# A change to a kernel

A Trainium2 kernel in raw Bass. Each change is traced through the code before it is run; then its result is given, and at the end why.

## The inputs

From the reference program:

~~~python
D_MODEL = 1024
BATCH = 1
SEQ = 512
DEPTH = 2
DEC_BATCH = 8
DEC_SEQ = 4
PAST_LEN = 4096
PAGE_SIZE = 128
HEAD_DIM = 64
GROUP_W = D_MODEL // 4
N_GH = GROUP_W // HEAD_DIM
D_MIX = 4 * GROUP_W
N_MEM = 256
XA_HEADS = 4
XA_HEAD_DIM = D_MODEL // XA_HEADS
D_FF = 4 * D_MODEL
CONV_W = 4
RGLRU_C = 8.0
RW_DECAY_RANK = D_MODEL // 16
RW_A_RANK = D_MODEL // 16
RW_GATE_RANK = D_MODEL // 8
RWKV_W = 3 * GROUP_W + RW_DECAY_RANK + RW_A_RANK + RW_GATE_RANK
MLSTM_W = 4 * GROUP_W + 2 * N_GH
RET_W = 4 * GROUP_W
RGLRU_W = 2 * GROUP_W
N_IN = MLSTM_W + RET_W + RGLRU_W + RWKV_W
CHUNK = 64
ROPE_BASE = 10000.0
ALPHA = (2.0 * DEPTH) ** 0.25
BETA = (8.0 * DEPTH) ** -0.25
LN_EPS = 1e-5
HEAD_EPS = 1e-6
RWKV_GN_EPS = 64e-5
kernel_name = 'hymba_mlstm_retnet_rglru_rwkv7_decoder_step'
F32 = jnp.float32
~~~

The reference program's inputs, by name, type and shape:

~~~text
x_prompt: float32 [1, 512, 1024]
x_sample: float32 [8, 4, 1024]
state_mlstm_C: float32 [2, 8, 4, 64, 64]
state_mlstm_n: float32 [2, 8, 4, 64]
state_mlstm_m: float32 [2, 8, 4]
state_ret: float32 [2, 8, 4, 64, 64]
state_rglru_h: float32 [2, 8, 256]
state_rglru_conv: float32 [2, 8, 3, 256]
state_rwkv_S: float32 [2, 8, 4, 64, 64]
state_rwkv_shift: float32 [2, 8, 1024]
cache_mem_k: float32 [2, 8, 256, 4, 256]
cache_mem_v: float32 [2, 8, 256, 4, 256]
mem_prompt: float32 [1, 256, 1024]
ln_in_g: float32 [1024]
ln_in_b: float32 [1024]
w_in: float32 [2, 1024, 3592]
mlstm_b_i: float32 [2, 4]
mlstm_b_f: float32 [2, 4]
mlstm_g: float32 [2, 256]
ret_g: float32 [2, 256]
conv_w: float32 [2, 4, 256]
conv_b: float32 [2, 256]
rg_w_a: float32 [2, 4, 64, 64]
rg_b_a: float32 [2, 256]
rg_w_x: float32 [2, 4, 64, 64]
rg_b_x: float32 [2, 256]
rg_lam: float32 [2, 256]
rwkv_mu: float32 [2, 1024]
rwkv_w0: float32 [2, 256]
rwkv_w2: float32 [2, 64, 256]
rwkv_a0: float32 [2, 256]
rwkv_a2: float32 [2, 64, 256]
rwkv_g2: float32 [2, 128, 256]
rwkv_k_k: float32 [2, 256]
rwkv_k_a: float32 [2, 256]
rwkv_r_k: float32 [2, 4, 64]
rwkv_lnx_g: float32 [2, 256]
rwkv_lnx_b: float32 [2, 256]
w_out: float32 [2, 1024, 1024]
ln1_g: float32 [2, 1024]
ln1_b: float32 [2, 1024]
xa_wq: float32 [2, 1024, 1024]
xa_wk: float32 [2, 1024, 1024]
xa_wv: float32 [2, 1024, 1024]
xa_wo: float32 [2, 1024, 1024]
ln2_g: float32 [2, 1024]
ln2_b: float32 [2, 1024]
w_up: float32 [2, 1024, 4096]
w_down: float32 [2, 4096, 1024]
ln3_g: float32 [2, 1024]
ln3_b: float32 [2, 1024]
~~~

## The kernel

This version passes the check below. Parts that the changes do not touch are left out, as marked.

~~~python
from contextlib import ExitStack
import concourse.bass as bass
from concourse import mybir
F32 = mybir.dt.float32
ALU = mybir.AluOpType
ACT = mybir.ActivationFunctionType
AX = mybir.AxisListType
P = 128
D = 1024
KC = D // P
DEPTH = 2
SEQ = 512
NB = 8
TS = 4
NS = NB * TS
NT = SEQ + NS
H = 4
HD = 64
FF = 4 * D
FC = FF // P
NMEM = 256
W512 = 512
# ... lines 23 to 27 left out
QSCALE = HD ** -0.5
# ... lines 29 to 37 left out
SLABS_IN = [(2056, 16), (2568, 20), (3080, 24), (0, 0), (512, 4), (1032, 8), (1544, 12)]
# ... lines 39 to 46 left out
def constants():
# ... lines 48 to 74 left out
    ds = np.zeros((P, H, NS))
# ... lines 76 to 79 left out
    hp = 2 * np.arange(2)[None, :] + (p // 64)[:, None]
# ... lines 81 to 94 left out
    sp = np.zeros((P, 2, P))
    sg = np.zeros((P, H, P))
    for h in range(H):
        for pr in range(2):
# ... lines 99 to 115 left out
    table, at, n = [], {}, 0
# ... lines 117 to 131 left out
    def up(self, ins, name, by=1):
        ins.then_inc(self[name], by)
        self.count[name] += by
        return self.count[name]
# ... lines 136 to 140 left out
        self.sig, self.psum = sig, psum
# ... lines 142 to 145 left out
    def begin(self, pe, key, b):
        assert key not in self.turn, key
        if self.uses[b]:
            pe.wait_ge(self.sig[f"free{b}"], self.uses[b])
        self.uses[b] += 1
        self.turn[key] = (b, self.uses[b])
        return self.psum[:, b, :]
    def filled(self, ins, key):
        ins.then_inc(self.sig[f"full{self.turn[key][0]}"], 1)
    def take(self, eng, key):
        b, n = self.turn[key]
        eng.wait_ge(self.sig[f"full{b}"], n)
        return self.psum[:, b, :]
    def give(self, ins, key):
        ins.then_inc(self.sig[f"free{self.turn[key][0]}"], 1)
    def given(self, eng, key):
        b, n = self.turn[key]
        eng.wait_ge(self.sig[f"free{b}"], n)
def build(nc, A, O, table, where):
    with ExitStack() as ctx:
        def sb(name, cols):
            return ctx.enter_context(nc.sbuf_tensor(name, [P, cols], F32))
        con = sb("con", table.shape[1])
        big = sb("big", 32 * NT)
# ... lines 170 to 172 left out
        tmp = sb("tmp", TMP)
        sm = sb("sm", 96)
        psum = ctx.enter_context(nc.psum_tensor("psum", [P, 8, 512], F32))
# ... lines 176 to 181 left out
        def cols(t, at, *shape):
            n = 1
            for s in shape:
                n *= s
            v = t[:, at:at + n]
            if len(shape) == 2:
                v = v.rearrange("p (a b) -> p a b", a=shape[0])
            if len(shape) == 3:
                v = v.rearrange("p (a b c) -> p a b c", a=shape[0], b=shape[1])
            if len(shape) == 4:
                v = v.rearrange("p (a b c d) -> p a b c d", a=shape[0], b=shape[1], c=shape[2])
            return v
# ... lines 194 to 199 left out
        xk = cols(xtok, 0, 5, D)
        wring = cols(ring, 0, 2, KC, W512)
# ... lines 202 to 204 left out
        ident = const("ident")
        lnp = cols(tmp, 0, 2, D)
        yp = O["y_prompt"].rearrange("a (t p) d -> p (a t) d", p=P)
        ys = O["y_sample"].rearrange("b t d -> (b t) d")
# ... lines 209 to 217 left out
        def ln_scalar(s, sig, i, T):
            n = TILES[T][1]
            s.wait_ge(sig["ln_var"], 5 * i + T + 1)
            r = rstd[:n, T:T + 1]
            s.wait_ge(sig["s"], sig.up(s.activation(r, mv[:n, T, 1:2], ACT.Ln, bias=const("eps")[:n, 3:4]), "s"))
            sig.up(s.activation(r, r, ACT.Exp, scale=-0.5), "ln_rstd")
        def ln_pool(g, sig, i, T):
            n = TILES[T][1]
            x = xk[:n, T, :]
            if T == 0:
                g.wait_ge(sig["ln_param"], 32 * (i + 1))
            g.wait_ge(sig["ln_norm"], 5 * i + T + 1)
            g.wait_ge(sig["g"], sig.up(g.tensor_tensor(x, x, lnp[:n, 0, :], ALU.mult), "g"))
            sig.up(g.tensor_tensor(x, x, lnp[:n, 1, :], ALU.add), "ln_done")
        def turn_x_tensor(pe, bk, sig, i, T, banks):
            t0, n = TILES[T]
            pe.wait_ge(sig["ln_done"], 5 * i + T + 1)
# ... lines 235 to 239 left out
        def turn_x_scalar(s, bk, sig, i, T):
            t0, n = TILES[T]
            for g in range(2):
                ps = bk.take(s, ("xT", i, T, g)).rearrange("p (c t) -> p c t", c=4)
                bk.give(s.activation(xTv[:, 4 * g:4 * g + 4, t0:t0 + n], ps[:, :, :n], ACT.Copy), ("xT", i, T, g))
# ... lines 245 to 247 left out
        s0 = Signals(nc, ctx, "in_")
        b0 = Banks(s0, psum)
        with nc.Block() as block:
            @block.tensor
            def _(pe):
                pe.wait_ge(s0["con"], 16)
                for T in range(5):
                    turn_x_tensor(pe, b0, s0, 0, T, (2 * (T % 2), 2 * (T % 2) + 1))
            @block.scalar
            def _(s):
                s.wait_ge(s0["con"], 16)
                for T in range(5):
                    ln_scalar(s, s0, 0, T)
                for T in range(5):
                    turn_x_scalar(s, b0, s0, 0, T)
            @block.vector
            def _(v):
                v.wait_ge(s0["x"], 32)
                for T in range(5):
                    ln_vector(v, s0, 0, T)
            @block.gpsimd
            def _(g):
                for T in range(5):
# ... lines 271 to 284 stand in the diff
        bk = Banks(sig, psum)
        with nc.Fori(0, DEPTH) as l:
            N_ROW_DMAS = len(ROWS) + 2
            N_SMALL_W = 11
            N_OUT1 = []
            def slab_read(sp, n):
                if n < 7:
                    bk.take(sp, ("z", SLABS_IN[n][1] + 3, 1))
                elif n < 9:
                    bk.take(sp, ("wout", 4, n - 7))
                elif n < 13:
                    bk.take(sp, ("kv", n - 9, 1))
                elif n < 15:
                    bk.take(sp, ("q", 4 * (n - 13) + 3, 1))
                elif n < 17:
                    bk.take(sp, ("wo", 4, n - 15))
                elif n < 25:
                    bk.take(sp, ("up", 4 * (n - 17) + 3, 1))
                elif (n - 25) % 4 == 3:
                    bk.take(sp, ("down", (n - 25) // 4, 4))
                else:
                    sp.wait_ge(sig["downread"], n - 25 + 1 - (n - 25) // 4)
            def out_slab(sp, n):
                if n < 9:
                    name, r, c = "w_out", 0, n - 7
                elif n < 13:
                    name, r, c = ("xa_wk", "xa_wv")[(n - 9) // 2], 0, (n - 9) % 2
                elif n < 15:
                    name, r, c = "xa_wq", 0, n - 13
                elif n < 17:
                    name, r, c = "xa_wo", 0, n - 15
                elif n < 25:
                    name, r, c = "w_up", 0, n - 17
                else:
                    name, r, c = "w_down", (n - 25) % 4, (n - 25) // 4
                slab_read(sp, n - 2)
                sp.dma_start(wring[:, n % 2], A[name][bass.ds(l, 1), r * D:(r + 1) * D, c * W512:(c + 1) * W512]
                             .rearrange("a (c p) n -> p (a c) n", p=P)).then_inc(sig[f"slab{n % 2}"], 16)
# ... lines 323 to 342 left out
            lamc = cols(tmp, region("tmp", 6), 3, 2)
# ... lines 344 to 347 left out
            SsT = cols(tmp, region("tmp", 1024), 2, NB, HD)
# ... lines 349 to 409 left out
            def slab_pe(pe, n):
                pe.wait_ge(sig[f"slab{n % 2}"], 16 * (n // 2 + 1))
                return wring[:, n % 2, :, :]
            def after(eng, ins, name):
                eng.wait_ge(sig[name], sig.up(ins, name))
# ... lines 415 to 423 left out
            def x_product(pe, key, bank, lhsT_list):
                product(pe, key, bank, lambda k: xTv[:, k, :], lhsT_list)
# ... lines 426 to 431 left out
            SPARE = [(n, SLABS_IN[n][1] + i, half, k) for n in (4, 5, 6) for i in range(4) for half in range(2) for k in range(KC)]
# ... lines 433 to 436 left out
            def spare_products(pe, point, count, banks):
                at = HALF_DONE.get("at", 0)
                for n, f, half, k in SPARE[at:at + count]:
                    if k == 0 and half == 0 and f == SLABS_IN[n][1]:
                        slab_pe(pe, n)
                    c = HALVES[half][1]
                    if k == 0:
                        bk.begin(pe, ("z", f, half), banks[half])
                    ps = psum[:, bk.turn[("z", f, half)][0], :c.stop - c.start]
                    i = f - SLABS_IN[n][1]
                    ins = pe.matmul(ps, wring[:, n % 2, k, i * P:(i + 1) * P], xTv[:, k, c], start=(k == 0), stop=(k == KC - 1))
                    if k == KC - 1:
                        bk.filled(ins, ("z", f, half))
                HALF_DONE["at"] = min(at + count, len(SPARE))
                HALF_DONE[point] = HALF_DONE["at"] // KC
            def finish_half(pe, point, banks, upto=0):
                at = HALF_DONE["at"]
                spare_products(pe, point, max(-at % KC, KC * upto - at), banks)
# ... lines 455 to 460 stand in the diff
                    ps = bk.begin(pe, ("prow2",), 5)
                    bk.filled(pe.transpose(ps[:, :64], prow2[:64, :], ident[:64, :64]), ("prow2",))
                    pe.wait_ge(sig["Sraw"], 16 * NB)
                    for pr in range(2):
                        ps = bk.begin(pe, ("SsT", pr), 6 + pr).rearrange("p (b c) -> p b c", b=4)
# ... lines 466 to 477 stand in the diff
                    for g in range(2):
                        for f in range(2):
                            product(pe, ("rg", g, f), f, lambda k: X1[:, f, :], [wax[:, g, f, :]])
                    gemm(2)
                    gemm(3)
# ... lines 483 to 490 left out
                    x_product(pe, ("gates",), 0, [wgate[:, k, 0:36] for k in range(KC)])
# ... lines 492 to 503 left out
                    for T in range(5):
# ... lines 505 to 556 left out
                        if T < 4:
# ... lines 558 to 571 left out
                            for cc in range(2):
                                c0 = cc * 64
# ... lines 574 to 783 left out
                def _(v):
# ... lines 785 to 795 left out
                    lam = pc[:, row["rg_lam"]]
                    sig.up(stt(lamc[:, 0, :], lam, -1.0, lam, ALU.mult, ALU.max), "lam")
                    one(ts(lamc[:, 1, :], lam, -1.0, 0.0, ALU.mult, ALU.max))
                    v.wait_ge(sig["lamln"], 1)
# ... lines 800 to 900 left out
                    for T in range(5):
# ... lines 902 to 927 left out
                        if T < 4:
                            bk.given(v, ("UV", T))
                            for cc in range(2):
                                c0, cn = 64 * cc, 2 * T + cc
# ... lines 932 to 1025 left out
                    for pre in ("A", "B"):
# ... lines 1027 to 1035 left out
                        for T in range(5):
# ... lines 1037 to 1091 left out
                            else:
# ... lines 1093 to 1109 left out
                                if pre == "A":
# ... lines 1111 to 1115 left out
                                    sig.up(v.memset(sm[:, 84:85], 0.0), "oc2")
                                bk.given(v, (pre + "nd", T))
                                sig.up(v.memset(sm[:, 85:86], 0.0), pre + "h")
# ... lines 1119 to 1126 left out
                        sig.up(ins, "y" + pre)
                    bk.take(v, ("orow2",))
                    bk.give(v.tensor_copy(orow2[:36, :], psum[:36, 6, :P]), ("orow2",))
# ... lines 1130 to 1141 stand in the diff
                            for half, c in HALVES:
                                z_half(f, half, c)
                    def z_half(f, half, c):
                        fn = ACT.Sigmoid if f in (6, 7) else ACT.Silu if f in (14, 15) else ACT.Copy
                        scale = QSCALE if f in (2, 3, 10, 11) else 1.0
                        ps = bk.take(s, ("z", f, half))
                        bk.give(act(z(f)[:, c], ps[:, 0:c.stop - c.start], fn, scale=scale), ("z", f, half))
                    def spare_tiles(point):
                        while spare_read[0] < HALF_DONE[point]:
                            n, f, half, _ = SPARE[KC * spare_read[0]]
                            z_half(f, half, HALVES[half][1])
                            spare_read[0] += 1
                    spare_read = [0]
# ... lines 1155 to 1160 stand in the diff
                    for g in range(2):
                        for f in range(2):
                            both(("rg", g, f), (X2, X4)[g][:, f, :], ACT.Sigmoid, bias=prm(("rg_b_a", "rg_b_x")[g], f))
                    s.wait_ge(sig["gg3"], 1)
                    sig.up(act(T28, T28, ACT.Sigmoid), "gg4")
                    s.wait_ge(sig["lamc"], 1)
                    for f in range(2):
                        act(X5[:, f, :], X2[:, f, :], ACT.Exp, scale=lamc[:, 2, f:f + 1])
                    for f in range(2):
                        sig.up(act(X2[:, f, :], X2[:, f, :], ACT.Tanh, scale=lamc[:, 1, f:f + 1]), "ga")
                    z_tiles(2)
                    s.wait_ge(sig["t1"], 1)
                    after(s, act(X1, X1, ACT.Ln), "s")
                    sig.up(act(X1, X1, ACT.Exp, scale=0.5), "sq1")
# ... lines 1175 to 1259 left out
                    for q in range(2):
                        for pr in range(2):
                            both(("bcA", q, pr), (X2, X4)[q][:, pr, :], ACT.Copy)
                    for T in range(5):
                        n = TILES[T][1]
                        bk.given(s, ("AG", T))
                        sig.up(act(Em[:n, :, :n], Em[:n, :, :n], ACT.Exp), "AE")
# ... lines 1267 to 1272 left out
                    norm("B", z(ZQ_B, 2), X4, 0)
                @block.gpsimd
                def _(g):
                    def done(ins, name="g"):
                        after(g, ins, name)
# ... lines 1278 to 1283 stand in the diff
                            z_wait(g, 23)
                            g.wait_ge(sig["yC"], 1)
                            g.wait_ge(sig["rows"], 16 * N_ROW_DMAS)
# ... lines 1287 to 1291 left out
                        done(g.tensor_tensor(d[:, :, 1:SEQ], a[:, :, 0:SEQ - 1], a[:, :, 1:SEQ], ALU.subtract))
                        done(g.tensor_scalar(d[:, :, 0:1], a[:, :, 0:1], -1.0, None, ALU.mult))
                        for f in range(4):
                            av, dv = segs(z(20 + 4 * gr + f)), segs(z(28 + f))
                            done(g.tensor_tensor(dv[:, :, 1:TS], av[:, :, 0:TS - 1], av[:, :, 1:TS], ALU.subtract))
# ... lines 1297 to 1325 left out
                    for pre, q0 in (("A", ZQ_A), ("B", ZQ_B)):
                        if pre == "B":
                            g.wait_ge(sig["rot"], 1)
                        for T in range(5):
                            t0, n = TILES[T]
                            if T or pre == "B":
# ... lines 1332 to 1335 left out
                            if pre == "B":
# ... lines 1337 to 1340 left out
                                else:
                                    for a in range(2):
                                        r = slice(a * HD, a * HD + HD)
                                        done(g.tensor_tensor(qspad[r, :, a, :], z(q0, 2)[r, :, SEQ:], const("xi_s", 2, NS)[r], ALU.mult), "Bqs")
                @block.sync
# ... lines 1346 to 1351 stand in the diff
                            a = a.rearrange("a b (f p) -> (a b f) p", p=P)
                        elif name == "conv_w":
# ... lines 1354 to 1356 left out
                        else:
                            a = a.rearrange("a (f p) -> (a f) p", p=P)
# ... lines 1359 to 1376 stand in the diff
                    sp.dma_start(wgate[:, :, 0:4], gsrc[:, :, 0:4]).then_inc(w, 16)
                    sp.dma_start(wgate[:, :, 32:36], gsrc[:, :, 4:8]).then_inc(w, 16)
                    for i, name in enumerate(("rg_w_a", "rg_w_x")):
                        for a in range(2):
                            r = slice(a * HD, a * HD + HD)
                            src = A[name][bass.ds(l, 1)].rearrange("z (q a) i j -> a i (z q) j", a=2)[a]
                            sp.dma_start(wax[r, i, :, r], src).then_inc(w, 16)
                    for i, name in enumerate(("rwkv_w2", "rwkv_a2")):
                        sp.dma_start(wwa[i * 64:i * 64 + 64, 2 * i:2 * i + 2, :].rearrange("p f c -> p (f c)"),
                                     A[name][bass.ds(l, 1)].rearrange("a k n -> (a k) n")).then_inc(w, 16)
                    sp.dma_start(wg2.rearrange("p f c -> p (f c)"), A["rwkv_g2"][bass.ds(l, 1)].rearrange("a k n -> (a k) n")).then_inc(w, 16)
                    sp.dma_start(bif[0:4, 0:1], A["mlstm_b_i"][bass.ds(l, 1)].rearrange("a h -> h a"), allow_slow_non_contiguous=True).then_inc(w, 16)
                    sp.dma_start(bif[32:36, 1:2], A["mlstm_b_f"][bass.ds(l, 1)].rearrange("a h -> h a"), allow_slow_non_contiguous=True).then_inc(w, 16)
                    sp.dma_start(m0[0:4, :], A["state_mlstm_m"][bass.ds(l, 1)].rearrange("a b h -> h (a b)"),
                                 allow_slow_non_contiguous=True).then_inc(sig["m0"], 16)
                    for n in range(2, 7):
                        in_slab(n)
                    def put(name, src, view, waits):
                        waits()
                        sp.dma_start(view(O[name][bass.ds(l, 1)]), src, allow_slow_non_contiguous=name in ("p_m", "s_m")).then_inc(sig["out1"], 16)
# ... lines 1397 to 1404 left out
                    for b in range(NB):
                        sp.dma_start(O["s_S"][bass.ds(l, 1), b].rearrange("a h v k -> v (a h) k"),
                                     Sraw[(b % 2) * HD:(b % 2) * HD + HD, b // 2]).then_inc(sig["Sout"], 16)
                    for a in range(2):
                        sp.dma_start(O["p_S"][bass.ds(l, 1), 0].rearrange("z (q a) v k -> a v (z q) k", a=2)[a],
# ... lines 1410 to 1412 left out
                    for name, dst, sem in (("state_mlstm_C", Cs, "As"), ("state_ret", Rs, "Bs")):
                        for pr in range(2):
                            src = A[name][bass.ds(l, 1), :, 2 * pr:2 * pr + 2].rearrange("a b h k v -> (h k) (a b) v")
                            sp.dma_start(dst[:, pr], src).then_inc(sig[sem], 16)
                    out_slab(sp, 7)
                    sp.wait_ge(sig["mrows"], 1)
                    put("p_m", mcar[0:4, 3:4], lambda o: o.rearrange("a b h -> h (a b)"), lambda: None)
# ... lines 1420 to 1427 stand in the diff
                        for pr in range(2):
                            bk.given(sp, (pre + "sts", pr))
                            put(sn, ss[:, pr], lambda o: o[:, :, 2 * pr:2 * pr + 2].rearrange("a b h k v -> (h k) (a b) v"), lambda: None)
                    bk.given(sp, ("orow2",))
                    put("p_h", orow2[0:2, :], lambda o: o.rearrange("a b (f p) -> (a b f) p", p=P), lambda: None)
# ... lines 1433 to 1439 stand in the diff
            Vp = cols(big, 16 * NT + 2048, 2, D)
            Kr = cols(big, 16 * NT + 4096, 2, 2, D)
            Vr = cols(tmp, 2048, 2, 2, D)
            kpt = cols(tmp, 6144, 2, D)
            KbT = [KpT, cols(tmp, 6144, KC, NMEM)]
            memT = cols(tmp, 8192, KC, NMEM)
# ... lines 1446 to 1449 left out
            pTs = cols(tmp, 8704, 2, P)
            mx = cols(tmp, 10240, 4)
# ... lines 1452 to 1457 stand in the diff
                for T in range(5):
                    t0, n = TILES[T]
                    for half in range(2):
                        ps = bk.begin(pe, (pre, T, half), 2 * (T % 2) + half)
                        for k in range(KC):
                            ins = pe.matmul(ps[:n, :], left[k][:, t0:t0 + n], w[half][:, k, :], start=(k == 0), stop=(k == KC - 1))
                        bk.filled(ins, (pre, T, half))
                    if T >= 2:
                        turn_x_tensor(pe, bk, sig, i, T - 2, (4, 5))
            def residual(v, key, T, half):
                n = TILES[T][1]
                x = xk[:n, T, half * W512:half * W512 + W512]
# ... lines 1470 to 1472 left out
            with nc.Block() as block:
                @block.tensor
                def _(pe):
# ... lines 1476 to 1529 left out
                    for T in range(4):
# ... lines 1531 to 1540 left out
                        for hp in range(2):
                            bk.given(pe, ("pT", T, hp))
                            ps = bk.begin(pe, ("pv", T, hp), hp).rearrange("p (c t) -> p c t", c=4)
                            for c in range(4):
                                h, col = 2 * hp + c // 2, (4 * hp + c) * P
# ... lines 1546 to 1560 left out
                    for b in range(NB):
                        if b < NB - 1:
                            turn_keys(b + 1)
                        for nt in range(2):
                            for g in range(2):
                                bk.given(pe, ("KbT", b, nt, g))
                        for h in range(H):
                            for nt in range(2):
                                for c in range(2):
                                    k = 2 * h + c
                                    ins = pe.matmul(sT_ps[:, nt, h, b, :], KbT[b % 2][:, k, nt * P:(nt + 1) * P],
                                                    qT[:, k, SEQ + TS * b:SEQ + TS * b + TS], start=(c == 0), stop=(c == 1))
# ... lines 1573 to 1578 left out
                    for nt in range(2):
                        ins = pe.transpose(ps[:, nt * P:(nt + 1) * P], sTs[:, nt, :], ident)
                    bk.filled(ins, ("ss",))
                    pe.wait_ge(sig["P"], 5)
                    ps = bk.begin(pe, ("pTs",), 4)
# ... lines 1584 to 1604 stand in the diff
                @block.vector
                def _(v):
                    v.wait_ge(sig["xres"], 32)
                    for T in range(5):
                        for half in range(2):
                            residual(v, ("wout", T, half), T, half)
                        ln_vector(v, sig, 0, T)
                    for T in range(4):
                        for hp in range(2):
                            ps = bk.take(v, ("s", T, hp)).rearrange("p (a n) -> p a n", a=2)
                            if T and hp == 0:
                                v.wait_ge(sig["P"], T)
                            sig.up(v.tensor_reduce(mx[:, 2 * hp:2 * hp + 2], ps, AX.X, ALU.max, negate=True), "max")
                        v.wait_ge(sig["exp"], H * (T + 1))
                        after(v, v.reciprocal(inv, sums), "v")
                        sig.up(v.tensor_tensor(Pm, Pm, inv.unsqueeze(2).broadcast_to([P, H, NMEM]), ALU.mult), "P")
                        for hp in range(2):
                            ps = bk.take(v, ("pT", T, hp))
                            bk.give(v.tensor_copy(pT[:, 2 * hp:2 * hp + 2].rearrange("p a n t -> p (a n t)"), ps), ("pT", T, hp))
                    for b in range(NB):
                        if b >= 2:
                            v.wait_ge(sig["KbTread"], b - 1)
                        for g in range(2):
                            ps = bk.take(v, ("KbT", b, 0, g)).rearrange("p (c t) -> p c t", c=4)
                            bk.give(v.tensor_copy(KbT[b % 2][:, 4 * g:4 * g + 4, 0:P], ps), ("KbT", b, 0, g))
                    ps = bk.take(v, ("sT",))
                    bk.give(v.tensor_copy(sTs.rearrange("p n t -> p (n t)"), ps[:, 0:256]), ("sT",))
                    ps = bk.take(v, ("ss",))
                    sig.up(v.tensor_reduce(mx[:, 0:1], ps[:, 0:256], AX.X, ALU.max, negate=True), "max")
# ... lines 1634 to 1641 stand in the diff
                        ln_vector(v, sig, 1, T)
# ... lines 1643 to 1654 stand in the diff
                            bk.give(act(memT[:, 4 * g:4 * g + 4, nt * P:(nt + 1) * P], ps, ACT.Copy), ("memT", nt, g))
                    for s_ in range(4):
                        dst = kpt if s_ < 2 else Vp
                        for nt in range(2):
                            ps = bk.take(s, ("kv", s_, nt))
                            bk.give(act(dst[:, nt, (s_ % 2) * W512:(s_ % 2) * W512 + W512], ps, ACT.Copy), ("kv", s_, nt))
                        if s_ < 2:
                            turn_x_scalar(s, bk, sig, 0, 3 + s_)
                        if s_ == 2:
                            for nt in range(2):
                                for g in range(2):
                                    ps = bk.take(s, ("KpT", nt, g)).rearrange("p (c t) -> p c t", c=4)
                                    bk.give(act(KpT[:, 4 * g:4 * g + 4, nt * P:(nt + 1) * P], ps, ACT.Copy), ("KpT", nt, g))
                    for f in range(KC):
                        for part, c in HALVES:
                            ps = bk.take(s, ("q", f, part))
                            bk.give(act(qT[:, f, c], ps[:, 0:c.stop - c.start], ACT.Copy, scale=XSCALE), ("q", f, part))
                    for T in range(4):
# ... lines 1673 to 1676 left out
                        for hp in range(2):
                            s.wait_ge(sig["max"], 2 * T + hp + 1)
                            ps = bk.take(s, ("s", T, hp)).rearrange("p (a n) -> p a n", a=2)
                            for a in range(2):
                                h = 2 * hp + a
                                ins = act(Pm[:, h, :], ps[:, a, :], ACT.Exp, bias=mx[:, h:h + 1], accum_out=sums[:, h:h + 1])
                                if a == 0:
                                    sig.up(ins, "exp")
                            bk.give(ins, ("s", T, hp))
                            bk.given(s, ("s", T, hp))
                            sig.up(s.copy(sm[:, 86:87], const("eps")[:, 0:1]), "exp")
                        for hp in range(2):
                            ps = bk.take(s, ("pv", T, hp)).rearrange("p (c t) -> p c t", c=4)
                            bk.give(act(aT[:, 4 * hp:4 * hp + 4, t0:t0 + n], ps, ACT.Copy), ("pv", T, hp))
                    for b in range(NB):
                        if b >= 2:
                            s.wait_ge(sig["KbTread"], b - 1)
                        for g in range(2):
                            ps = bk.take(s, ("KbT", b, 1, g)).rearrange("p (c t) -> p c t", c=4)
                            bk.give(act(KbT[b % 2][:, 4 * g:4 * g + 4, P:2 * P], ps, ACT.Copy), ("KbT", b, 1, g))
                    s.wait_ge(sig["max"], 9)
                    ps = bk.take(s, ("ss",))
# ... lines 1699 to 1722 stand in the diff
                    out_slab(sp, 10)
                    def kv_load(name, dst, b, s_):
                        sp.dma_start(dst[:, b % 2], A[name][bass.ds(l, 1), b].rearrange("a (t p) h d -> p (a t) (h d)", p=P)).then_inc(sig[f"{s_}{b % 2}"], 16)
                    kv_load("cache_mem_v", Vr, 0, "V")
                    kv_load("cache_mem_v", Vr, 1, "V")
                    out_slab(sp, 11)
                    out_slab(sp, 12)
# ... lines 1730 to 1734 left out
                    sp.wait_ge(sig["ln_done"], 5)
                    ln_params(sp, sig, A["ln2_g"][bass.ds(l, 1)].rearrange("a n -> (a n)"), A["ln2_b"][bass.ds(l, 1)].rearrange("a n -> (a n)"))
                    for nt in range(2):
                        bk.given(sp, ("kv", 1, nt))
                    sp.dma_start(O["p_mem_k"][bass.ds(l, 1)].rearrange("a b (t p) h d -> p (a b t) (h d)", p=P), kpt).then_inc(sig["memout"], 16)
                    out_slab(sp, 13)
# ... lines 1741 to 1743 left out
                    sp.dma_start(O["p_mem_v"][bass.ds(l, 1)].rearrange("a b (t p) h d -> p (a b t) (h d)", p=P), Vp).then_inc(sig["memout"], 16)
# ... lines 1745 to 1758 left out
            with nc.Block() as block:
                @block.tensor
                def _(pe):
                    for g in range(2):
                        bk.given(pe, ("xT", 1, 4, g))
                    for n in range(8):
                        w = slab_pe(pe, 17 + n)
                        for i in range(4):
                            f = 4 * n + i
                            x_product(pe, ("up", f), f % 2, [w[:, k, i * P:(i + 1) * P] for k in range(KC)])
                    for half in range(2):
                        for ks in range(4):
                            w = slab_pe(pe, 25 + 4 * half + ks)
                            if half == 0:
                                pe.wait_ge(sig["h"], 8 * (ks + 1))
                            for T in range(5):
                                t0, n = TILES[T]
                                key = ("down", half, T)
                                if ks == 0:
                                    bk.begin(pe, key, T if half == 0 else (5 + T) % 8)
                                ps = psum[:, bk.turn[key][0], :]
                                for k in range(KC):
                                    ins = pe.matmul(ps[:n, :], hT[:, ks * KC + k, t0:t0 + n], w[:, k, :],
                                                    start=(ks == 0 and k == 0), stop=(ks == 3 and k == KC - 1))
                                if ks == 3:
                                    bk.filled(ins, key)
                                    if half == 1 and T >= 2:
                                        turn_x_tensor(pe, bk, sig, 2, T - 2, (2, 3))
                                elif T == 4:
                                    sig.up(ins, "downread")
                    turn_x_tensor(pe, bk, sig, 2, 3, (2, 3))
                    turn_x_tensor(pe, bk, sig, 2, 4, (2, 3))
                @block.vector
                def _(v):
                    for T in range(5):
                        residual(v, ("down", 0, T), T, 0)
                    for T in range(5):
                        residual(v, ("down", 1, T), T, 1)
                        ln_vector(v, sig, 2, T)
                @block.scalar
                def _(s):
                    for f in range(FC):
                        for part, c in HALVES:
                            ps = bk.take(s, ("up", f, part))
# ... lines 1803 to 1814 stand in the diff
                    for T in range(5):
                        ln_pool(g, sig, 2, T)
                @block.sync
                def _(sp):
# ... lines 1819 to 1829 stand in the diff
         ("p_S", (DEPTH, 1, H, HD, HD)), ("p_shift", (DEPTH, 1, D)),
         ("p_mem_k", (DEPTH, 1, NMEM, H, 256)), ("p_mem_v", (DEPTH, 1, NMEM, H, 256)),
# ... lines 1832 to 1834 left out
def kernel(**inputs):
# ... lines 1836 to 1839 left out
    arrays, ins, outs = {}, {}, {}
# ... lines 1841 to 1843 left out
        ins[name] = nc.dram_tensor("in_" + name, a.shape, F32, kind="ExternalInput").ap()
    table, where = constants()
    arrays["in_table"] = table
# ... lines 1847 to 1852 left out
~~~

## The check

Each version is built for the chip and then run in the instruction-level simulator with its race detector on. The run must end, and the outputs must be finite and agree with the reference within bounds. A version can fail by a data race, a semaphore race, a deadlock, NaN or inf, wrong values, a read of memory that it has not written, or a refusal by the build. The simulator fills memory that was never written with NaN and refuses most reads of bytes that still belong to an earlier tile.

## Change 1, to the kernel above

~~~diff
--- before.py
+++ after.py
@@ -271,14 +271,10 @@
                     ln_pool(g, s0, 0, T)
             @block.sync
             def _(sp):
-                sp.dma_start(con[:, :], table).then_inc(s0["con"], 16)
                 sp.dma_start(xk[:, 0:4, :], A["x_prompt"].rearrange("a (t p) d -> p (a t) d", p=P)).then_inc(s0["x"], 16)
                 sp.dma_start(xk[:NS, 4, :], A["x_sample"].rearrange("b t d -> (b t) d")).then_inc(s0["x"], 16)
                 ln_params(sp, s0, A["ln_in_g"], A["ln_in_b"])
-                sp.wait_ge(s0["ln_done"], 5)
-                sp.dma_start(yp, xk[:, 0:4, :]).then_inc(s0["y"], 16)
-                sp.dma_start(ys, xk[:NS, 4, :]).then_inc(s0["y"], 16)
-                sp.wait_ge(s0["y"], 32)
+                sp.dma_start(con[:, :], table).then_inc(s0["con"], 16)
         engines = list(nc.engines.keys())
         nc.multi_engine_barrier(engines, sems_to_clear=s0.numbers())
         sig = Signals(nc, ctx, "")
@@ -455,6 +451,12 @@
             with nc.Block() as block:
                 @block.tensor
                 def _(pe):
+                    def gemm(n):
+                        c0, f0 = SLABS_IN[n]
+                        w = slab_pe(pe, n)
+                        for i in range(4):
+                            x_product(pe, ("z", f0 + i), (f0 + i) % 2, [w[:, k, i * P:(i + 1) * P] for k in range(KC)])
+                    gemm(0)
                     pe.wait_ge(sig["rows"], 16 * N_ROW_DMAS)
                     ps = bk.begin(pe, ("prow",), 4)
                     bk.filled(pe.transpose(ps[:, :N_ROWS], prow[:N_ROWS, :], ident[:N_ROWS, :N_ROWS]), ("prow",))
@@ -466,12 +468,6 @@
                         for b4 in range(4):
                             ins = pe.transpose(ps[:, b4, :], Sraw[:, b4, 2 * pr:2 * pr + 2, :].rearrange("p a b -> p (a b)"), ident)
                         bk.filled(ins, ("SsT", pr))
-                    def gemm(n):
-                        c0, f0 = SLABS_IN[n]
-                        w = slab_pe(pe, n)
-                        for i in range(4):
-                            x_product(pe, ("z", f0 + i), (f0 + i) % 2, [w[:, k, i * P:(i + 1) * P] for k in range(KC)])
-                    gemm(0)
                     gemm(1)
                     pe.wait_ge(sig["small_w"], 16 * N_SMALL_W)
                     pe.wait_ge(sig["xc"], 1)
@@ -1130,12 +1126,10 @@
                 @block.scalar
                 def _(s):
                     act = s.activation
-                    for pr in range(2):
-                        ps = bk.take(s, ("SsT", pr))
-                        bk.give(act(SsT[:, pr].rearrange("p b v -> p (b v)"), ps, ACT.Copy), ("SsT", pr))
-                    s.wait_ge(sig["lam"], 1)
-                    after(s, act(lamc[:, 0, :], lamc[:, 0, :], ACT.Exp, scale=-1.0), "s")
-                    sig.up(act(lamc[:, 0, :], lamc[:, 0, :], ACT.Ln, bias=1.0), "lamln")
+                    def lam_decay():
+                        s.wait_ge(sig["lam"], 1)
+                        after(s, act(lamc[:, 0, :], lamc[:, 0, :], ACT.Exp, scale=-1.0), "s")
+                        sig.up(act(lamc[:, 0, :], lamc[:, 0, :], ACT.Ln, bias=1.0), "lamln")
                     def z_tiles(n):
                         f0 = SLABS_IN[n][1]
                         for f in range(f0, f0 + 4):
@@ -1155,6 +1149,10 @@
                     def both(key, dst, fn, **kw_):
                         drain(s, key, lambda ps, c: act(dst[:, c], ps, fn, **kw_))
                     z_tiles(0)
+                    for pr in range(2):
+                        ps = bk.take(s, ("SsT", pr))
+                        bk.give(act(SsT[:, pr].rearrange("p b v -> p (b v)"), ps, ACT.Copy), ("SsT", pr))
+                    lam_decay()
                     z_wait(s, 19)
                     sig.up(act(T28, z(ZG_C, 2), ACT.Square), "gg2")
                     z_tiles(1)
@@ -1278,6 +1276,7 @@
                     done(g.memset(wgate, 0.0))
                     done(g.memset(wax, 0.0))
                     done(g.memset(wwa, 0.0), "wzero")
+                    g.wait_ge(sig["y"], 32)
                     done(g.memset(dpad, 0.0))
                     for gr in range(2):
                         if gr == 0:
@@ -1346,6 +1345,17 @@
                 def _(sp):
                     def lay(name):
                         return A[name][bass.ds(l, 1)]
+                    def slab(n, src):
+                        if n >= 2:
+                            slab_read(sp, n - 2)
+                        sp.dma_start(wring[:, n % 2], src).then_inc(sig[f"slab{n % 2}"], 16)
+                    def in_slab(n):
+                        c0 = SLABS_IN[n][0]
+                        slab(n, A["w_in"][bass.ds(l, 1), :, c0:c0 + W512].rearrange("a (c p) n -> p (a c) n", p=P))
+                    in_slab(0)
+                    in_slab(1)
+                    sp.dma_start(yp, xk[:, 0:4, :]).then_inc(sig["y"], 16)
+                    sp.dma_start(ys, xk[:NS, 4, :]).then_inc(sig["y"], 16)
                     for name, (r0, k) in ROWS.items():
                         a = lay(name)
                         if name == "state_rwkv_shift" or name == "state_rglru_h":
@@ -1359,18 +1369,10 @@
                         sp.dma_start(prow[r0:r0 + k, :], a).then_inc(sig["rows"], 16)
                     sp.dma_start(prow2[0:48, :], lay("state_rglru_conv").rearrange("a b i (f p) -> (a b i f) p", p=P)).then_inc(sig["rows"], 16)
                     sp.dma_start(prow2[48:64, :], lay("state_mlstm_n").rearrange("a b (q h) d -> (a b q) (h d)", h=2)).then_inc(sig["rows"], 16)
+                    sp.wait_ge(sig["y"], 32)
                     for b in range(NB):
                         src = A["state_rwkv_S"][bass.ds(l, 1), b].rearrange("a h v k -> v (a h) k")
                         sp.dma_start(Sraw[(b % 2) * HD:(b % 2) * HD + HD, b // 2], src).then_inc(sig["Sraw"], 16)
-                    def slab(n, src):
-                        if n >= 2:
-                            slab_read(sp, n - 2)
-                        sp.dma_start(wring[:, n % 2], src).then_inc(sig[f"slab{n % 2}"], 16)
-                    def in_slab(n):
-                        c0 = SLABS_IN[n][0]
-                        slab(n, A["w_in"][bass.ds(l, 1), :, c0:c0 + W512].rearrange("a (c p) n -> p (a c) n", p=P))
-                    in_slab(0)
-                    in_slab(1)
                     sp.wait_ge(sig["wzero"], 1)
                     w = sig["small_w"]
                     gsrc = A["w_in"][bass.ds(l, 1), :, GATE_COL:GATE_COL + 8].rearrange("a (c p) n -> p (a c) n", p=P)
@@ -1420,8 +1422,6 @@
                     put("s_m", m0[0:4, :], lambda o: o.rearrange("a b h -> h (a b)"), lambda: None)
                     for pre, st, ss, pn, sn in (("A", Cb, Cs, "p_C", "s_C"), ("B", Rb, Rs, "p_R", "s_R")):
                         sp.wait_ge(sig[pre + "state"], 4)
-                        if pre == "B":
-                            out_slab(sp, 8)
                         for a in range(2):
                             r = slice(a * HD, a * HD + HD)
                             put(pn, st[r, :, r], lambda o: o[:, 0].rearrange("z (q a) k v -> a k (z q) v", a=2)[a], lambda: None)
@@ -1433,7 +1433,6 @@
                     put("s_h", orow2[2:18, :], lambda o: o.rearrange("a b (f p) -> (a b f) p", p=P), lambda: None)
                     put("p_n", orow2[18:20, :], lambda o: o.rearrange("a b (q h) d -> (a b q) (h d)", h=2), lambda: None)
                     put("s_n", orow2[20:36, :], lambda o: o.rearrange("a b (q h) d -> (a b q) (h d)", h=2), lambda: None)
-                    sp.wait_ge(sig["out1"], 16 * len(N_OUT1))
             qT = z(0, 8)
             aT = z(8, 8)
             KpT = cols(big, 16 * NT, KC, NMEM)
@@ -1452,6 +1451,8 @@
             sums = cols(tmp, 10244, 4)
             inv = cols(tmp, 10248, 4)
             mems = Kr[:, 0]
+            pOwn = cols(big, 16 * NT + 4096, NB, 2, P)
+            pvs = cols(tmp, 10260, 2, W512)
             Y = [z(f) for f in (6, 7, 14, 15, 18, 19, 20, 21)]
             def project_tensor(pe, pre, left, slabs, i):
                 w = [slab_pe(pe, n) for n in slabs]
@@ -1584,21 +1585,29 @@
                     for nt in range(2):
                         ins = pe.transpose(ps[:, nt * P:(nt + 1) * P], Ps[:, nt * P:(nt + 1) * P], ident)
                     bk.filled(ins, ("pTs",))
-                    bk.given(pe, ("pTs",))
-                    ps = bk.begin(pe, ("pvs",), 5)[:, 0:256].rearrange("p (c b t) -> p c b t", c=KC, b=NB)
+                    for half in range(2):
+                        bk.begin(pe, ("pvs", half), 5 + half)
                     for b in range(NB):
                         pe.wait_ge(sig[f"V{b % 2}"], 16 * (b // 2 + 1))
-                        for c in range(KC):
+                        pe.wait_ge(sig["pOwn"], b + 1)
+                        for half in range(2):
                             for nt in range(2):
-                                col = (c // 2) * NS + TS * b
-                                ins = pe.matmul(ps[:, c, b, :], Vr[:, b % 2, nt, c * P:(c + 1) * P], pTs[:, nt, col:col + TS],
-                                                start=(nt == 0), stop=(nt == 1))
+                                ins = pe.matmul(psum[:, 5 + half, :], pOwn[:, b, nt, :], Vr[:, b % 2, nt, half * W512:half * W512 + W512],
+                                                start=(b == 0 and nt == 0), stop=(b == NB - 1 and nt == 1))
+                            if b == NB - 1:
+                                bk.filled(ins, ("pvs", half))
                         if b < NB - 1:
                             sig.up(ins, "Vread")
-                    bk.filled(ins, ("pvs",))
                     for hp in range(2):
                         bk.given(pe, ("pv", 3, hp))
-                    bk.given(pe, ("pvs",))
+                    for half in range(2):
+                        bk.given(pe, ("pvs", half))
+                        ps = bk.begin(pe, ("pvT", half), 5 + half).rearrange("p (c t) -> p c t", c=4)
+                        for c in range(4):
+                            ins = pe.transpose(ps[:, c, :], pvs[:, half, c * P:(c + 1) * P], ident)
+                        bk.filled(ins, ("pvT", half))
+                    for half in range(2):
+                        bk.given(pe, ("pvT", half))
                     project_tensor(pe, "wo", [aT[:, c, :] for c in range(KC)], (15, 16), 1)
                     turn_x_tensor(pe, bk, sig, 1, 3, (4, 5))
                     turn_x_tensor(pe, bk, sig, 1, 4, (4, 5))
@@ -1634,8 +1643,16 @@
                     v.wait_ge(sig["exp"], 17)
                     after(v, v.reciprocal(inv[:, 0:1], sums[:, 0:1]), "v")
                     sig.up(v.tensor_scalar(Ps, Ps, inv[:, 0:1], None, ALU.mult), "P")
+                    v.wait_ge(sig["pOwn0"], 1)
                     ps = bk.take(v, ("pTs",))
-                    bk.give(v.tensor_copy(pTs.rearrange("p n t -> p (n t)"), ps[:, 0:256]), ("pTs",))
+                    pT_ps = ps[:, 0:256].rearrange("p (n h b t) -> p n h b t", n=2, h=H, b=NB)
+                    for b in range(NB):
+                        ins = v.tensor_copy(pOwn[:, b].rearrange("p n (h b t) -> p n h b t", h=H, b=NB)[:, :, :, b, :], pT_ps[:, :, :, b, :])
+                        if b < NB - 1:
+                            sig.up(ins, "pOwn")
+                    bk.give(ins, ("pTs",))
+                    bk.given(v, ("pTs",))
+                    sig.up(v.memset(sm[:, 80:81], 0.0), "pOwn")
                     for T in range(5):
                         for half in range(2):
                             residual(v, ("wo", T, half), T, half)
@@ -1643,12 +1660,10 @@
                 @block.scalar
                 def _(s):
                     act = s.activation
-                    for T in range(3):
+                    for T in range(5):
                         ln_scalar(s, sig, 0, T)
-                    for T in (3, 4):
-                        ln_scalar(s, sig, 0, T)
-                        turn_x_scalar(s, bk, sig, 0, T - 3)
-                    turn_x_scalar(s, bk, sig, 0, 2)
+                        if T >= 2:
+                            turn_x_scalar(s, bk, sig, 0, T - 2)
                     for nt in range(2):
                         for g in range(2):
                             ps = bk.take(s, ("memT", nt, g)).rearrange("p (c t) -> p c t", c=4)
@@ -1699,24 +1714,36 @@
                     bk.give(act(Ps, ps[:, 0:256], ACT.Exp, bias=mx[:, 0:1], accum_out=sums[:, 0:1]), ("ss",))
                     bk.given(s, ("ss",))
                     sig.up(s.copy(sm[:, 86:87], const("eps")[:, 0:1]), "exp")
-                    ps = bk.take(s, ("pvs",))[:, 0:256].rearrange("p (c t) -> p c t", c=KC)
-                    bk.give(act(aT[:, :, SEQ:], ps, ACT.Copy), ("pvs",))
-                    for T in range(3):
+                    for half in range(2):
+                        ps = bk.take(s, ("pvs", half))
+                        bk.give(act(pvs[:, half, :], ps, ACT.Copy), ("pvs", half))
+                    for half in range(2):
+                        ps = bk.take(s, ("pvT", half)).rearrange("p (c h t) -> p c h t", c=4, h=H)
+                        for a in range(2):
+                            h = 2 * half + a
+                            ins = act(aT[:, 2 * h:2 * h + 2, SEQ:], ps[:, 2 * a:2 * a + 2, h, :], ACT.Copy)
+                        bk.give(ins, ("pvT", half))
+                    for T in range(5):
                         ln_scalar(s, sig, 1, T)
+                        if T >= 2:
+                            turn_x_scalar(s, bk, sig, 1, T - 2)
                     for T in (3, 4):
-                        ln_scalar(s, sig, 1, T)
-                        turn_x_scalar(s, bk, sig, 1, T - 3)
-                    for T in (2, 3, 4):
                         turn_x_scalar(s, bk, sig, 1, T)
                 @block.gpsimd
                 def _(g):
-                    for i in range(2):
-                        for T in range(5):
-                            ln_pool(g, sig, i, T)
+                    for T in range(5):
+                        ln_pool(g, sig, 0, T)
+                    bk.take(g, ("KbT", NB - 2, 1, 1))
+                    after(g, g.memset(pOwn, 0.0), "g")
+                    sig.up(g.memset(sm[:, 79:80], 0.0), "pOwn0")
+                    for T in range(5):
+                        ln_pool(g, sig, 1, T)
                 @block.sync
                 def _(sp):
                     sp.dma_start(xk[:, 0:4, :], yp).then_inc(sig["xres"], 16)
                     sp.dma_start(xk[:NS, 4, :], ys).then_inc(sig["xres"], 16)
+                    out_slab(sp, 8)
+                    sp.wait_ge(sig["out1"], 16 * len(N_OUT1))
                     ln_params(sp, sig, A["ln1_g"][bass.ds(l, 1)].rearrange("a n -> (a n)"), A["ln1_b"][bass.ds(l, 1)].rearrange("a n -> (a n)"))
                     sp.dma_start(mems, A["mem_prompt"].rearrange("a (t p) d -> p (a t) d", p=P)).then_inc(sig["mem"], 16)
                     out_slab(sp, 9)
@@ -1803,12 +1830,11 @@
                             bk.give(s.activation(hT[:, f, c], ps[:, 0:c.stop - c.start], ACT.Relu), ("up", f, part))
                             bk.given(s, ("up", f, part))
                         sig.up(s.activation(hT[:, f, :], hT[:, f, :], ACT.Square), "h")
-                    for T in range(3):
+                    for T in range(5):
                         ln_scalar(s, sig, 2, T)
+                        if T >= 2:
+                            turn_x_scalar(s, bk, sig, 2, T - 2)
                     for T in (3, 4):
-                        ln_scalar(s, sig, 2, T)
-                        turn_x_scalar(s, bk, sig, 2, T - 3)
-                    for T in (2, 3, 4):
                         turn_x_scalar(s, bk, sig, 2, T)
                 @block.gpsimd
                 def _(g):
@@ -1819,11 +1845,13 @@
                     ln_params(sp, sig, A["ln3_g"][bass.ds(l, 1)].rearrange("a n -> (a n)"), A["ln3_b"][bass.ds(l, 1)].rearrange("a n -> (a n)"))
                     for n in range(19, 33):
                         out_slab(sp, n)
-                    sp.wait_ge(sig["ln_done"], 15)
-                    sp.dma_start(yp, xk[:, 0:4, :]).then_inc(sig["y"], 16)
-                    sp.dma_start(ys, xk[:NS, 4, :]).then_inc(sig["y"], 16)
-                    sp.wait_ge(sig["y"], 32)
             nc.multi_engine_barrier(engines, sems_to_clear=sig.numbers())
+        with nc.Block() as block:
+            @block.sync
+            def _(sp):
+                sp.dma_start(yp, xk[:, 0:4, :]).then_inc(s0["out"], 16)
+                sp.dma_start(ys, xk[:NS, 4, :]).then_inc(s0["out"], 16)
+                sp.wait_ge(s0["out"], 32)
 _OUTS = [("y_prompt", (1, SEQ, D)), ("y_sample", (NB, TS, D)),
          ("p_C", (DEPTH, 1, H, HD, HD)), ("p_n", (DEPTH, 1, H, HD)), ("p_m", (DEPTH, 1, H)),
          ("p_R", (DEPTH, 1, H, HD, HD)), ("p_h", (DEPTH, 1, 256)), ("p_conv", (DEPTH, 1, 3, 256)),
~~~

### Trace

1. The hunks, in order.
   - Input block: the `con` load moves last, and the `y_prompt`/`y_sample` stores with their `ln_done` and `y` waits go.
   - PE: `gemm(0)` moves ahead of the `prow`, `prow2` and `SsT` transposes.
   - ScalarE: `z_tiles(0)` moves ahead of the `SsT` copies and `lam_decay()`.
   - GpSimd: a `y` wait before `dpad`.
   - Sync: slabs 0 and 1 first, then the `yp`/`ys` stores, and a `y` wait before `Sraw`.
   - Sync: `out_slab(sp, 8)` and the `out1` wait move to the second block, after the two `xres` loads.
   - New `pOwn` (in `big`) and `pvs` (in `tmp`); the sample attention product is rewritten over banks 5 and 6.
   - VectorE fills `pOwn`, GpSimd zeroes it, and semaphores `pOwn` and `pOwn0` appear.
   - The layernorm and turn loops interleave differently.
   - The closing stores move after the loop, on `s0["out"]`.

2. Input block. Does anything read `con` early? ScalarE and PE both wait `s0["con"]` at 16, VectorE waits `x` at 32, and GpSimd waits `ln_param`. With sync's `ln_done` wait gone, PE still waits `ln_done` up to 5 in `turn_x_tensor` for T = 4, and ScalarE takes those turns, so `xk` is final before `multi_engine_barrier`.

3. The `yp` stores in the loop read `xk` at the start of each layer. `y` reaches 32 from two increments of 16. GpSimd waits 32 before `dpad`, and sync waits 32 before `Sraw`. GpSimd signals `wzero` before its `y` wait, and sync waits `wzero` only after both stores are issued, so no cycle forms. The later `xk <- yp` load comes after sync's own wait at 32, so the DRAM write-then-read is ordered by the full count, which the Trainium skill (DMA: Bandwidth & Descriptors) requires.

4. Does PE's early `gemm(0)` deadlock? It needs slab 0 (sync's first DMA) and fills z 16..19 on `(f0 + i) % 2` and whatever second bank `product` uses. ScalarE's first work is now `z_tiles(0)`, which drains those four. PE next does `prow` (4), `prow2` (5) and `SsT` (6, 7), and ScalarE next takes `SsT`, then `lam`. VectorE's `lamln` wait needs ScalarE to pass `SsT`, which needs `Sraw`, which needs sync's `y` wait. None of these waits for VectorE past `lam` on a printed line. The chain runs forward.

5. `pOwn` memory. `cols(big, 16*NT + 4096, NB, 2, P)` is 8·2·128 = 2048 columns, 12800 to 14848. `Kr` begins at the same column with 4096 columns, so `pOwn` is exactly `Kr[:, 0]`, the slot of b = 0, 2, 4, 6. Can the memset hit keys still being read? GpSimd waits `bk.take(g, ("KbT", NB - 2, 1, 1))`, the last transpose group of b = 6. Matmuls complete in program order by the Trainium skill (TensorE: Matmul & The Clock Gate), so the earlier groups are done too. b = 7 goes to slot 1. The memset is waited through `"g"` before `pOwn0` rises, and VectorE waits `pOwn0` at 1.

6. VectorE fill. `pOwn[:, b]` is [128, 2, 128], split as h = 4, b = 8, t = 4; taking index b gives [128, 2, 4, 4], as does `pT_ps[:, :, :, b, :]`. For b = 0..6 `pOwn` rises to 1..7; b = 7 gives bank 4, VectorE waits that free, and the `sm[:, 80:81]` memset raises `pOwn` to 8. PE waits `b + 1`: 1, 4 at b = 3, 8 at b = 7. Each count covers its copy.

7. PE product. The stationary `pOwn[:, b, nt, :]` is 128 by 128, the moving `Vr` slice 128 by 512, one whole bank. `start` holds only at b = 0, nt = 0 and `stop` at b = 7, nt = 1, per half. Do two open groups clear each other's bits? They use banks 5 and 6, and the zero region is one bank. Rows of other samples get zero columns, so row 32h + 4b + t sums only sample b. `Vread` rises on half 1, nt 1, the last read of `Vr[:, b % 2]`, for b = 0..6. `filled` runs once per half.

8. Turn back. ScalarE copies both halves to `pvs` and gives. PE waits each, begins `("pvT", half)` on the same bank, and transposes four chunks into 512 columns. For head h = 2·half + a, ScalarE reads chunks 2a..2a+1, row group h, into `aT` chunks 2h..2h+1 from `SEQ` on; 32 columns each side, order (b, t). For h = 3: half 1, chunks 2..3, `aT` 6..7. This is right. PE waits both `pvT` gives before `wo`. The removed PE wait on `pTs` is covered by the `pOwn` counts and by `begin` when bank 4 is reused.

9. `pvs` spans columns 10260 to 11284 of `tmp`. `TMP` and the placements of lines 1446 to 1449 are left out; `inv` ends at 10252, so no overlap is printed.

10. Interleaving: do ScalarE and PE agree? PE turns T−2 after projecting T = 2, 3, 4 on banks 4 and 5; ScalarE now runs ln 0, 1, 2, turn 0, ln 3, turn 1, ln 4, turn 2. Turn 0 needs projection 2, which ln 2 already implied. Turn 1's banks are freed by turn 0, before ln 3. Turns 3 and 4 follow in the `kv` loop or at the tail. The third block has the same shape on banks 2 and 3. It closes.

11. The `out1` wait. Sync now issues `xk <- yp` before `sp.wait_ge(sig["out1"], 16 * len(N_OUT1))`. Can this overwrite sources of pending `put` stores? It does so only if `mcar`, `m0`, `Cb`, `Cs`, `Rb`, `Rs`, `orow2` or the unseen sources lie in `xtok`. Their allocation is left out; the new waits show `dpad` and `Sraw` as the guarded users, and `Sraw` goes out on `Sout`, not `out1`. VectorE's early writes wait `xres` and go to `xk` and statistics; GpSimd's affine waits `ln_param`, issued after `out1`, so the turns also follow it. `mems` into `big` follows too. `out_slab(sp, 8)` waits slab 6's last product through `slab_read`.

12. The end. After the loop, sync stores `xk` on `s0["out"]` and waits 32. Nothing else uses that name, and the loop's barrier precedes it. `sig.numbers()` is cleared after `pOwn`, `pOwn0` and `y` have been met.

13. Weighing. No printed line yields a fault. The riskiest new access with its guard printed is the `pOwn` memset over `Kr[:, 0]`, closed by the `("KbT", NB - 2, 1, 1)` take. The remaining doubt is the `xk` reload ahead of the `out1` wait, which could be a data race if a `put` source sits in `xtok`; that placement is not printed. The forecast is a pass, with that race as the main alternative.

Verdict before the run: it passes the check (chance of passing: 64 in 100).

### Result

The version passed the check.

## Why change 1 passed

A near version failed with a data race:

~~~text
RaceCondition: Single-core race (core 0)
WRITE(big) without proper synchronization with prior op WRITE(big) which is Pool instruction #118, but this WRITE is only synchronized with Pool instructions through #117.
Prior Instruction I-5682 :  PL Memset wait:S[full5]>=27 out=[dt.float32@big_set+8704:[[17408, 128], [1, 2048]]] mode=Const constant=0  update:S[g]++1
Current Instruction I-5269 : DVE TensorCopy wait:S[full4]>=58 out=[dt.float32@big_set+8704:[[17408, 128], [256, 4], [1, 128]]] in=[dt.float32@psum_set+2048:[[4096, 128], [1, 512]]]  update:S[free4]++1
~~~

From that version to this one:

~~~diff
--- before.py
+++ after.py
@@ -1452,5 +1452,5 @@
             inv = cols(tmp, 10248, 4)
             mems = Kr[:, 0]
-            pOwn = cols(big, 16 * NT, NB, 2, P)
+            pOwn = cols(big, 16 * NT + 4096, NB, 2, P)
             pvs = cols(tmp, 10260, 2, W512)
             Y = [z(f) for f in (6, 7, 14, 15, 18, 19, 20, 21)]
@@ -1734,8 +1734,5 @@
                     for T in range(5):
                         ln_pool(g, sig, 0, T)
-                    for nt in range(2):
-                        bk.given(g, ("KpT", 1, nt))
-                    for hp in range(2):
-                        bk.take(g, ("s", 3, hp))
+                    bk.take(g, ("KbT", NB - 2, 1, 1))
                     after(g, g.memset(pOwn, 0.0), "g")
                     sig.up(g.memset(sm[:, 79:80], 0.0), "pOwn0")
~~~

The riskiest access is GpSimd's `memset(pOwn, 0.0)`, because `pOwn` borrows space. Here it starts at 16·544 + 4096 = 12800 and has 8·2·128 = 2048 columns, exactly `Kr[:, 0]`, the staging slot of samples 0, 2, 4 and 6. `bk.take(g, ("KbT", NB - 2, 1, 1))` holds it until that transpose group of b = 6; b = 7 stages in slot 1. That this is the last reader needs the order inside `turn_keys`, which is left out.

The near version put `pOwn` at `16 * NT` = 8704. That is `KpT`, which is also `KbT[0]`, written again by each even sample's transposed keys. Its waits, `("KpT", 1, nt)` and `("s", 3, hp)`, cover only the prompt use of that space. The message matches: the Memset covers `big_set+8704` for 2048 columns, and the DVE TensorCopy writes the same base with 4 chunks of 128 at step 256, the shape of `KbT[b % 2][:, 4 * g:4 * g + 4, 0:P]` for g = 0 and an even b (likely b = 0). DVE was synchronized with Pool only through #117, and the Memset is #118.

The rule is in the message: two writes of the same bytes need an ordering. Moving the base takes `pOwn` off `KbT[0]`; the new take orders it after the staged keys' use. The old waits with the new base were not run.

The trace in hindsight. The forecast was right. Step 5 decided it: it placed `pOwn` at 12800 to 14848, matched it to `Kr[:, 0]`, and tied the memset to the take for b = 6. Step 5 rests on the unprinted group order in `turn_keys`. Step 9 relied on placements left out, and step 11 could not place the `put` sources; the clean run reports no race there in the simulator. The run settles neither for a chip.

To carry over. When a change gives a new buffer borrowed space, list every name that covers those columns, including list entries such as `KbT[0]`, and check that the first write waits for the last use under all of them.
